# A change to a kernel

A Trainium2 kernel in raw Bass. Each change is traced through the code before it is run; then its result is given, and at the end why.

## The inputs

From the reference program:

~~~python
D_MODEL = 1024
BATCH = 1
SEQ = 512
DEPTH = 1
DEC_BATCH = 8
DEC_SEQ = 1
PAST_LEN = 4096
PAGE_SIZE = 128
W_SCONV = D_MODEL
K_SCONV = 3
W_CCONV = D_MODEL
K_CCONV = 31
D_IN_ALL = 3 * W_SCONV + 2 * W_CCONV + 2 * D_MODEL
N_EXPERTS = 64
TOP_K = 8
N_GROUPS = 8
TOPK_GROUPS = 4
D_EXPERT = D_MODEL // 4
D_SHARED = D_EXPERT
ROUTED_SCALE = 2.5
RMS_EPS = 1e-6
LN_EPS = 1e-5
kernel_name = "hybrid_gconv_conformer_moe_step"
_drawn_inputs = setup_inputs
def setup_inputs(seed: int = 0) -> dict:
    key = jax.random.key(seed)
    ks = list(jax.random.split(key, 40))
    nrm = lambda k, shape, s: jax.random.normal(k, shape, jnp.float32) * s
    L, D, E, F = DEPTH, D_MODEL, N_EXPERTS, D_EXPERT
    return {
        'x_prompt': nrm(ks[0], (BATCH, SEQ, D), 1.0),
        'x_sample': nrm(ks[1], (DEC_BATCH, DEC_SEQ, D), 1.0),
        'state_sconv': nrm(ks[2], (L, DEC_BATCH, K_SCONV - 1, W_SCONV), 1.0),
        'state_cconv': nrm(ks[3], (L, DEC_BATCH, K_CCONV - 1, W_CCONV), 0.5),
        'c_prompt': nrm(ks[4], (BATCH, D), 1.0),
        'c_sample': nrm(ks[5], (DEC_BATCH, D), 1.0),
        'w_ada': nrm(ks[6], (L, D, 6 * D), 0.5 * D ** -0.5),
        'b_ada': nrm(ks[7], (L, 6 * D), 0.02),
        'g_pre1': 1.0 + nrm(ks[8], (L, D), 0.02),
        'g_post1': 1.0 + nrm(ks[9], (L, D), 0.02),
        'g_pre2': 1.0 + nrm(ks[10], (L, D), 0.02),
        'g_post2': 1.0 + nrm(ks[11], (L, D), 0.02),
        'w_in': nrm(ks[12], (L, D, D_IN_ALL), D ** -0.5),
        'w_sconv': nrm(ks[13], (L, K_SCONV, W_SCONV), K_SCONV ** -0.5),
        'w_out_a': nrm(ks[14], (L, W_SCONV, D), W_SCONV ** -0.5),
        'w_cconv': nrm(ks[15], (L, K_CCONV, W_CCONV), K_CCONV ** -0.5),
        'b_cconv': nrm(ks[16], (L, W_CCONV), 0.02),
        'ln_g': 1.0 + nrm(ks[17], (L, W_CCONV), 0.02),
        'ln_b': nrm(ks[18], (L, W_CCONV), 0.02),
        'w_out_b': nrm(ks[19], (L, W_CCONV, D), W_CCONV ** -0.5),
        'b_out_b': nrm(ks[20], (L, D), 0.02),
        'w_o': nrm(ks[21], (L, D, D), D ** -0.5),
        'w_router': nrm(ks[22], (L, D, E), D ** -0.5),
        'e_bias': nrm(ks[23], (L, E), 0.01),
        'w1': nrm(ks[24], (L, E, D, F), D ** -0.5),
        'w3': nrm(ks[25], (L, E, D, F), D ** -0.5),
        'w2': nrm(ks[26], (L, E, F, D), F ** -0.5),
        'ws1': nrm(ks[27], (L, D, D_SHARED), D ** -0.5),
        'ws3': nrm(ks[28], (L, D, D_SHARED), D ** -0.5),
        'ws2': nrm(ks[29], (L, D_SHARED, D), D_SHARED ** -0.5),
    }
def setup_inputs(seed=0):
    import zlib
    import numpy as np
    out = dict(_drawn_inputs(seed))
    spreads = {}
    factors = {'g_post1': 3.122, 'g_post2': 8.0, 'ln_g': 5.758}
    for name, (base, spread) in spreads.items():
        noise = np.random.default_rng([zlib.crc32(name.encode()), seed]).standard_normal(out[name].shape)
        drawn = base * np.exp(spread * noise) if base else spread * noise
        out[name] = __import__('jax').numpy.asarray(drawn.astype(out[name].dtype))
    for name, factor in factors.items():
        out[name] = (out[name] * factor).astype(out[name].dtype)
    return out
~~~

## The kernel

This version passes the check below. Parts that the changes do not touch are left out, as marked.

~~~python
from contextlib import ExitStack
import concourse.bass as bass
from concourse import mybir
F32 = mybir.dt.float32
F32R = mybir.dt.float32r
F16 = mybir.dt.float16
I32 = mybir.dt.int32
U32 = mybir.dt.uint32
ALU = mybir.AluOpType
ACT = mybir.ActivationFunctionType
AX = mybir.AxisListType
ds = bass.ds
P = 128
# ... lines 14 to 23 left out
):
    D = x_prompt.shape[2]
    NP = x_prompt.shape[1]
    NS = x_sample.shape[0]
    T = NP + NS
# ... lines 29 to 31 left out
    E, FE = w1.shape[1], w1.shape[3]
    TT = (T + P - 1) // P
    LAST = T - (TT - 1) * P
    TOPK, NG, TOPG = 8, 8, 4
    EG = E // NG
    NSEQ = NS + 1
    STRIP = P // 2
    STRIPS = (T * TOPK + E * (STRIP - 1)) // STRIP
    STEPS = (STRIPS + 3) // 4 * 2
    JOBS = STEPS + 2
    FT = FE // P
    assert T % 2 == 0 and FT == 2 and C == 8 and LAST == NS and E == 64 and NP % P == 0
# ... lines 44 to 48 left out
    with ctx:
# ... lines 50 to 55 left out
        R = C * T
# ... lines 57 to 69 left out
        act5 = sb("act5", [P, 5 * R])
# ... lines 71 to 91 left out
        x_stok = va_flat[0:NS, 0:D]
# ... lines 93 to 104 left out
        hflat = act5[:, R:2 * R]
        yb = hflat[:, 2 * D:4 * D].rearrange("p (b d) -> p b d", b=2)
        gmat = hflat[:, 0:D].rearrange("p (b i h m) -> p b i h m", b=4, i=TT - 1, h=2)
# ... lines 108 to 125 left out
        def slot_part(s_, a, n):
            if s_ < RING:
                return ring[:, s_, a:a + n]
            a += (s_ - RING) * SLOT + 2 * R
            return act5[:, a:a + n]
        def blocks(t):
            return t.rearrange("p (b d) -> p b d", b=4)
        YF = 4 * D
        y_first = [blocks(t) for t in (xflat[:, 0:YF], slot_part(5, 0, YF), slot_part(0, 0, YF), slot_part(1, 0, YF))]
        y_last = [blocks(t) for t in (slot_part(2, 0, YF), slot_part(3, 0, YF), slot_part(4, 0, YF), xflat[:, 0:YF])]
        ws2_back = slot_part(5, YF, 2 * D).rearrange("p (k n) -> p k n", k=FT)
        x1b = [slot_part(0, YF, D), slot_part(0, YF + D, D), slot_part(1, YF, D), slot_part(1, YF + D, D), slot_part(2, YF, D)]
        G2, G2s = slot_part(2, YF + D, D), slot_part(3, YF, D)[0:NS, :]
        ysmp = slot_part(3, YF + D, D)[0:NS * TOPK, :]
        outb = [yb[:, 0, :], yb[:, 1, :], hflat[:, D:2 * D]]
        ident = sb("ident", [P, P])
        avg = sb("avg", [P, P])
        upper = sb("upper", [P, P], F16)
        ones16 = sb("ones16", [P, P], F16)
        firstrow = sb("firstrow", [NSEQ, P])
        CG = 4
        fold = sb("fold", [P, NSEQ])
# ... lines 148 to 154 left out
        stB = act5[:, 4 * R + 2 * D:4 * R + 2 * D + C * NS * (KC - 1)].rearrange("p (c n) -> p c n", c=C)
        assert 2 * D + C * NS * (KC - 1) <= R
        wide_n = [KC - 1 + NP, NS * KC, KS - 1 + NP, NS * KS, NS * KC]
# ... lines 158 to 161 left out
        glus, us, tmps = (cbuf(n).rearrange("p (s k) -> p s k", s=NS) for n in (1, 3, 4))
# ... lines 163 to 185 left out
        smp = sb("smp", [P, C, NS])
# ... lines 187 to 198 left out
        rowT = sb("rowT", [P, JOBS], I32)
        table = sb("table", [1, 5, E], I32)
        first_at, steps_of, used_by, half_of, few = (table[:, n, :] for n in range(5))
        gidx = sb("gidx", [P, 6], I32)
# ... lines 203 to 208 stand in the diff
        bms = sb("bms", [P, NS])
        gpart = rs[:, 256:384].rearrange("p (n k) -> p n k", k=4)
        gcol, gpart_s, gcol_s, gmat_s = rs[:, 384:416], rs[0:NS * TOPK, 416:420], rs[0:NS * TOPK, 420:421], rs[0:NS * TOPK, 424:424 + NS]
        ps = ctx.enter_context(nc.psum_tensor("ps", [P, 8, 512], F32))
# ... lines 213 to 219 left out
        spill = sem("spill")
# ... lines 221 to 225 left out
        names = ("w_hi w_lo ada_row arow_done ada_T h_dve va_hi_act va_lo_pool h_lo_dve cv_lo_dve m_lo_dve sg_done ain_done acs_done abs_done glu_done ada2_done u_done v_done va_done "
                 "pa_chain pool_chain "
                 "vecs_pe vecs_act cT_pe cT_act xT_pe xT_act xs_pe xs_act xsq_act xstat_pe xrt_act stB_pe stB_act csilu_act "
                 "s1_dve xn_dve h_act h_s_dve tails_pe tailrows_act p2_dve "
                 "mean_pe cen_dve lrt_act ln_dve s_act x1_dve x1n_dve h2_act h2_s_dve logits_pe "
                 "lt_act score0_dve score_s_act mask_dve rank_pe idx_dve table_dve late_chain t_dve "
# ... lines 232 to 238 stand in the diff
        xg_in = sem("xg_in")
# ... lines 240 to 249 stand in the diff
            return ap.rearrange("p c t -> p (c t)")
        half = [(0, HT), (HT, T)]
        block = ctx.enter_context(nc.Block())
        @block.sync
        def _(sp):
# ... lines 255 to 260 left out
            def passed():
                sp.sem_inc(S["passed"], 1)
            with sp.Fori(0, C // 2) as it:
                def ada_chunk(s):
                    chunk = sp.snap(it * 1024 + (s * 512 + 2 * D), min_val=2 * D, max_val=6 * D - 512)
                    sp.wait_ge(S["ada_row"], it * 2 + (s + 4))
                    passed()
                    sp.dma_start(ada_w[2], w_ada[0, :, ds(chunk, 512)].rearrange("(k p) n -> p k n", p=P)
                                 ).then_inc(w_late, 16)
                for jj in range(2):
                    j = it * 2 + jj
                    for i, a in enumerate((4, 3, 0, 2, 1, 5, 6)):
# ... lines 273 to 275 left out
                        passed()
# ... lines 277 to 315 left out
            def refill(e, before, u):
                slot = (u + 1) % DEEP
                steps = sp.value_load(used_by[0:1, ds(before, 1)], min_val=1, max_val=STEPS)
                sp.wait_ge(S["ex3"], steps)
                passed()
                up_weights(e, slot)
                sp.wait_ge(S["ex_y"], steps + 1)
                passed()
# ... lines 324 to 329 left out
            def slot_free(e):
                steps = sp.value_load(used_by[0:1, e:e + 1], min_val=1, max_val=STEPS)
                sp.wait_ge(S["ex_y"], steps + 1)
                passed()
# ... lines 334 to 336 left out
            def tile_rows(dst, i, h, landed):
                at = i * P * TOPK + h * P * TOPK // 2
                sp.dma_start(dst[i], y_rows[at:at + P * TOPK // 2, :].rearrange("(b p) d -> p b d", p=P)).then_inc(landed, 16)
            sp.wait_ge(spill, 16 * TT)
            slot_free(E - 6)
            sp.dma_start(ws2_back, w_src(ws2, 0, D)).then_inc(w_late, 16)
            slot_free(E - 5)
# ... lines 344 to 353 stand in the diff
            x1_back(2)
            x1_back(3)
            tile_rows(y_first, 3, 1, y_first_in)
            slot_free(E - 3)
# ... lines 358 to 371 stand in the diff
                dst = y_prompt[0, i * P:(i + 1) * P, :] if i < TT - 1 else y_sample.rearrange("n a d -> (n a) d")
                sp.dma_start(dst, outb[n % 3][0:P if i < TT - 1 else LAST, :]).then_inc(tile_out[n % 3], 16)
            sp.wait_ge(out_done, 16 * 6)
            for b in range(3):
                sp.wait_ge(tile_out[b], 16 * (2 if b < TT - 3 else 1))
        @block.gpsimd
        def _(pool):
            n_step = [0]
            def link(ins):
                n_step[0] += 1
                ins.then_inc(pool_step, 1)
                pool.wait_ge(pool_step, n_step[0])
            for n in ("glu_done", "u_done", "va_done", "acs_done", "abs_done", "ain_done", "ada2_done", "v_done",
                      "m_done", "t_cp", "ex_yd", "ex_y"):
                pool.sem_inc(S[n], 1)
            pool.sem_inc(S["w_lo"], NU)
            pool.sem_inc(S["g_done"], 2)
            pool.sem_inc(S["m_chain"], 4)
            pool.sem_inc(S["yb_free"], 3)
            link(pool.memset(ident[:, :], 0.0))
            pool.affine_select(out=ident[:, :], in_=ident[:, :], compare_op=ALU.not_equal, fill=1.0, base=0,
# ... lines 393 to 419 left out
            for dst, pattern, base in ((kv[:, 0:TT - 1, :], [[half_rows, TT - 1], [half_rows, 2], [1, 4]], -half_rows),
                                       (kv[:, TT - 1, :], [[NS * TOPK // 2, 2], [1, 4]], (TT - 2) * half_rows)):
# ... lines 422 to 438 left out
            with pool.Fori(0, C // 2) as it:
                for jj in range(2):
                    j = it * 2 + jj
                    for i in range(NU):
                        f = NU * jj + i
                        split_lo(it * 14 + (f + 2), (i + 2) % NU, f % 2)
                        if i == 3:
# ... lines 446 to 450 left out
                            pool.tensor_copy(us[:, :, 0:KS - 1],
                                             vecs[:, V_SA:V_SA + 128].rearrange("p (n k c) -> p n k c", n=NS, c=C)[:, :, :, ds(j, 1)]
# ... lines 453 to 483 left out
            def wait_here():
                pool.sem_inc(S["passed"], 1)
            def gather(p, u):
                pool.tensor_copy(gidx[:, u:u + 1], idxT[:, ds(p, 1)]).then_inc(S["gcopy"], 1)
                pool.wait_ge(S["gcopy"], p + 1)
# ... lines 489 to 492 left out
            def scatter(p, u):
                pool.wait_ge(S["ex_yd"], p + 3)
                pool.tensor_copy(sidx[:, u:u + 1], rowT[:, ds(p, 1)]).then_inc(S["scopy"], 1)
                pool.wait_ge(S["scopy"], p + 1)
                wait_here()
                pool.indirect_dma_start(out=y_rows, out_offset=bass.IndirectOffsetOnAxis(ap=sidx[:, u:u + 1], axis=0),
                                        in_=yb[:, u, :], in_offset=None,
                                        bounds_check=last_y, oob_is_err=False).then_inc(y_out[u], 16)
            def rows_gone(u, gone):
                pool.wait_ge(y_out[u], gone)
                pool.sem_inc(S["yb_free"], 1)
            def step(it, u, gone, first=False):
# ... lines 505 to 509 left out
                if not first or p > 2:
                    rows_gone(1 - u, gone + 16 * u)
# ... lines 512 to 514 left out
            more = pool.value_load(few[0:1, 1:2], min_val=E // 4 - 2, max_val=STEPS // 2 - 2)
# ... lines 516 to 518 left out
            with pool.Fori(0, more) as it:
                for u in range(2):
                    step(it + 2, u, it * 16 + 16)
            odd = pool.value_load(few[0:1, 3:4], min_val=0, max_val=1)
            with pool.If(odd > 0):
                p = more * 2 + 4
                pool.wait_ge(S["exT"], p * 2 + 2)
                gather(p + 1, 1)
                scatter(p - 2, 0)
# ... lines 528 to 546 stand in the diff
                ins.then_inc(S[name], 1)
            act.dma_start(c_tok[0:1, :], c_prompt).then_inc(crow_in, 16)
            act.dma_start(c_tok[1:NSEQ, :], c_sample).then_inc(crow_in, 16)
            act.dma_start(x_stok, x_sample.rearrange("n a d -> (n a) d")).then_inc(crow_in, 16)
            for base, n, t in ((V_ADA, 48, b_ada.rearrange("l (r c) -> (l r) c", c=P)),
# ... lines 552 to 567 left out
            for c in range(C):
                act.wait_ge(S["xT_pe"], c + 1)
                mark(act.activation(xT[:, c, 0:NP], ps[:, c % 4, 0:NP], ACT.Copy), "xT_act")
            act.wait_ge(S["xs_pe"], 1)
            mark(act.activation(xT[:, :, NP:T], ps[:, 5, 0:C * NS].rearrange("p (c s) -> p c s", c=C), ACT.Copy), "xs_act")
            act.wait_ge(crow_in, 48)
            mark(act.activation(c_tok, c_tok, ACT.Silu), "csilu_act")
            act.wait_ge(S["xs_act"], 1)
            for c in range(C):
                mark(act.activation(hT[:, c, :], xT[:, c, :], ACT.Square), "xsq_act")
            act.wait_ge(S["cT_pe"], 1)
            act.wait_ge(consts, 12)
            mark(act.activation(scT[:, :, 0:NSEQ], ps[:, 4, 0:C * NSEQ].rearrange("p (c s) -> p c s", c=C), ACT.Copy), "cT_act")
            act.wait_ge(S["xstat_pe"], 1)
            for h, (a, b) in enumerate(half):
                mark(act.activation(rs[:, a:b], ps[:, 6 + h, 0:HT], ACT.Sqrt, bias=eps[:, 0:1]), "xrt_act")
            for q in range(4):
                act.wait_ge(S["ada_row"], q + 1)
                mark(act.activation(arow[:, q * 512:(q + 1) * 512], ps[:, q, :], ACT.Copy), "arow_done")
            act.wait_ge(S["vecs_pe"], 1)
            mark(act.activation(vecs[:, 0:NV], ps[:, 5, 0:NV], ACT.Copy), "vecs_act")
# ... lines 589 to 593 left out
            for c in range(C):
                act.wait_ge(S["h_dve"], c + 1)
                mark(act.activation(h_hi[:, c, 0:NP], hT[:, c, 0:NP], ACT.Copy), "h_act")
            W2 = NS * (KC - 1)
            for q in range(4):
                act.wait_ge(S["stB_pe"], q + 1)
                mark(act.activation(stB[:, 2 * q:2 * q + 2, :].rearrange("p c n -> p (c n)"), ps[:, 4 + q, 0:2 * W2],
# ... lines 601 to 614 left out
            with act.Fori(0, C // 2) as it:
                for jj in range(2):
                    j = it * 2 + jj
                    for i in range(NU):
# ... lines 619 to 625 left out
                        elif i == 2:
# ... lines 627 to 630 left out
                            act.activation(tail[:, ds(j, 1), KC - 1:KC - 1 + NS].rearrange("p a n -> p (a n)"),
# ... lines 632 to 649 left out
            def preload(func):
                act.activation(red[:, 3:4], eps[:, 0:1], func)
# ... lines 652 to 659 left out
            def silu(j):
# ... lines 661 to 664 left out
                mark(ins, "s_act")
# ... lines 666 to 675 left out
            for h, (a, b) in enumerate(half):
                mark(act.activation(rs[:, a:b], ps[:, 6 + h, 0:HT], ACT.Sqrt, bias=eps[:, 1:2]), "lrt_act")
# ... lines 678 to 688 left out
            mark(act.activation(tailrows[:, :], ps[0:48, 6:8, :].rearrange("p b n -> p (b n)"), ACT.Copy), "tailrows_act")
            act.wait_ge(S["tails_pe"], 2)
            mark(act.activation(grow, ps[0:NSEQ, 4:6, :].rearrange("p b n -> p (b n)"), ACT.Copy), "tailrows_act")
# ... lines 692 to 695 left out
            act.dma_start(new_cconv_s[0, :, KC - 2, :], tailrows[KC - 1:KC - 1 + NS, :]).then_inc(out_done, 16)
# ... lines 697 to 713 left out
            for h, (a, b) in enumerate(half):
                mark(act.activation(rs[:, a:b], ps[:, 6 + h, 0:HT], ACT.Sqrt, bias=eps[:, 0:1]), "lrt_act")
# ... lines 716 to 720 left out
            for h, (a, b) in enumerate(half):
                mark(act.activation(rs[:, a:b], ps[:, 4 + h, 0:HT], ACT.Sqrt, bias=eps[:, 0:1]), "lrt_act")
# ... lines 723 to 731 left out
            for c in range(C - 2):
                act.wait_ge(S["x1n_dve"], c + 1)
                mark(act.activation(hT[:, c, 0:NP], hT[:, c, 0:NP], ACT.Identity, bias=ada[:, 3, c, 0:1],
                                    scale=s1[:, c, 0:1]), "h2_act")
            act.wait_ge(S["logits_pe"], 1)
            for h, (a, b) in enumerate(half):
                mark(act.activation(sg[:, a:b], ps[:, 4 + h, 0:HT], ACT.Copy), "lt_act")
            act.wait_ge(S["logits_pe"], 2)
            act.wait_ge(S["score0_dve"], 1)
            mark(act.activation(score[:, 0:TT - 1, :], ps[:, 6, 0:(TT - 1) * E].rearrange("p (i e) -> p i e", e=E), ACT.Sigmoid), "score_s_act")
# ... lines 742 to 786 left out
            def evict(p, u):
                act.wait_ge(S["ex_y"], p + 1)
                act.wait_ge(S["yb_free"], p + 1)
                act.activation(yb[:, 1 - u, :], ps[:, 4:6, :].rearrange("p b n -> p (b n)"), ACT.Copy).then_inc(S["ex_yd"], 1)
# ... lines 791 to 806 left out
            with act.If(odd > 0):
                one_pass(pairs * 2, 0)
                evict(pairs * 2 + 1, 1)
                act.sem_inc(S["passed"], 1)
            with act.If(odd < 1):
                evict(pairs * 2, 0)
                act.sem_inc(S["passed"], 1)
            preload(ACT.Sqrt)
            for n in range(TT):
                rows, f = (P if order[n] < TT - 1 else LAST), bank_of[n]
                act.wait_ge(S["stat_mm"], 3 * C + n + 1)
                act.activation(sflat[0:rows, 0:D], ps[0:rows, f:f + 2, :].rearrange("p b n -> p (b n)"), ACT.Square,
                               accum_out=nrm[0:rows, 0, n:n + 1]).then_inc(S["fin_sq"], 1)
                act.wait_ge(S["fin_sq"], n + 1)
                act.activation(nrm[0:rows, 1, n:n + 1], nrm[0:rows, 0, n:n + 1], ACT.Sqrt, bias=eps[0:rows, 0:1], scale=1.0 / D).then_inc(S["fin_rt"], 1)
        @block.vector
        def _(dve):
            counts = {}
            def link(ins, name=None, wait=True):
                key = name or "dve_step"
                counts[key] = counts.get(key, 0) + 1
                ins.then_inc(S[name] if name else dve_step, 1)
                if wait:
                    dve.wait_ge(S[name] if name else dve_step, counts[key])
            tt, ts, stt = dve.tensor_tensor, dve.tensor_scalar, dve.scalar_tensor_tensor
# ... lines 832 to 834 left out
            link(dve.tensor_reduce(m4[:, :], ident[:, :].rearrange("p (m k) -> p k m", k=4), AX.X, ALU.add), wait=False)
            link(dve.tensor_reduce(bm[:, :], ident[:, :].rearrange("p (m k) -> p m k", k=4), AX.X, ALU.add))
            link(dve.tensor_reduce(bms[:, :], bm[:, 0:2 * NS].rearrange("p (h t) -> p t h", h=2), AX.X, ALU.add), wait=False)
            dve.wait_ge(S["xrt_act"], 2)
            link(dve.reciprocal(rs[:, :], rs[:, :]))
            for c in range(C):
                link(tt(hT[:, c, :], xT[:, c, :], rs[:, :], ALU.mult), "xn_dve", wait=False)
# ... lines 842 to 851 left out
            for c in range(C + 2):
                if c < C:
                    ts(hT[:, c, 0:NP], hT[:, c, 0:NP], s1[:, c, 0:1], ada[:, 0, c, 0:1], ALU.mult, ALU.add).then_inc(S["h_dve"], 1)
# ... lines 855 to 862 left out
            with dve.Fori(0, C // 2) as it:
                for jj in range(2):
# ... lines 865 to 878 left out
                    chain(dve.tensor_copy(glus[:, :, 0:KC - 1], at(stB[:, ds(j, 1), :]).rearrange("p (n k) -> p n k", n=NS)))
# ... lines 880 to 885 left out
                    chain(ts(acc[0], glu[:, 0:NP], vecs[:, ds(j + V_WC, 1)], vecs[:, ds(j + V_BC, 1)], ALU.mult, ALU.add))
                    chain(ts(acc[1], glu[:, 1:1 + NP], vecs[:, ds(j + (V_WC + 8), 1)], None, ALU.mult))
                    for k in range(2, KC):
                        chain(stt(out=acc[k % 2] if k != KC - 2 else cvj, in0=glu[:, k:k + NP], scalar=vecs[:, ds(j + (V_WC + 8 * k), 1)], in1=acc[k % 2],
                                  op0=ALU.mult, op1=ALU.add))
                        if k == 4:
                            chain(tt(tmps[:, :, :], glus[:, :, :], wk.to_broadcast([P, NS, KC]), ALU.mult))
                        elif k == 6:
                            chain(dve.tensor_reduce(smp[:, 0, :], tmps[:, :, :], AX.X, ALU.add))
                        elif k == 8:
                            chain(ts(at(cv[:, ds(j, 1), NP:T]), smp[:, 0, :], vecs[:, ds(j + V_BC, 1)], None, ALU.add))
                        elif k == 16:
                            dve.wait_ge(S["u_done"], j + 2)
                            dve.wait_ge(S["va_done"], j + 1)
                            chain(ts(vv[:, 0:NP], up[:, 0:NP], vecs[:, ds(j + V_SC, 1)], None, ALU.mult))
# ... lines 901 to 904 left out
                        elif k == 22:
                            chain(tt(tmps[:, :, 0:KS], us[:, :, :], ws.to_broadcast([P, NS, KS]), ALU.mult))
                        elif k == 24:
                            dve.tensor_reduce(vv[:, NP:T], tmps[:, :, 0:KS], AX.X, ALU.add).then_inc(S["v_done"], 1)
# ... lines 909 to 936 left out
            for j in range(C):
                link(tt(cv[:, j, :], cv[:, j, :], rs[:, :], ALU.mult), "ln_dve", wait=False)
# ... lines 939 to 963 left out
            tt(fold2, ident[:, 0:E], ident[:, E:2 * E], ALU.add).then_inc(S["p2_dve"], 1)
# ... lines 965 to 970 left out
            link(tt(tT[:, :, NP:T], smp[:, :, :], rs[:, NP:T].unsqueeze(1).to_broadcast([P, C, NS]), ALU.mult))
# ... lines 972 to 980 left out
            link(tt(smp[:, :, :], xT[:, :, NP:T], rs[:, NP:T].unsqueeze(1).to_broadcast([P, C, NS]), ALU.mult))
            link(tt(smp[:, :, :], smp[:, :, :], s1[:, :, 1:NSEQ], ALU.mult))
            link(tt(hT[:, :, NP:T], smp[:, :, :], ada[:, 3, :, 1:NSEQ], ALU.add), "h2_s_dve")
            for c in range(C):
                link(tt(hT[:, c, 0:NP], xT[:, c, 0:NP], rs[:, 0:NP], ALU.mult), "x1n_dve", wait=False)
            dve.wait_ge(S["x1n_dve"], C)
            for c in range(C - 2, C):
                ts(hT[:, c, 0:NP], hT[:, c, 0:NP], s1[:, c, 0:1], ada[:, 3, c, 0:1], ALU.mult, ALU.add).then_inc(S["h2_dve"], 1)
# ... lines 989 to 996 left out
            first_strip = red[:, 0:1]
# ... lines 998 to 1001 left out
            gs, g8, gi, gm, gneg, t8, wk8, wsum, wk9, val8 = (s8(n) for n in range(10))
# ... lines 1003 to 1006 left out
            for i in range(TT):
                for q in range(NG):
                    link(dve.max(out=top[:, q, 8 * i:8 * i + 8], in_=sel[:, i, q * EG:(q + 1) * EG]),
                         wait=(i == TT - 1 and q == NG - 1))
            tops = top[:, :, 0:8 * TT].rearrange("p q (i r) -> p i q r", r=8)
            link(tt(gs, tops[:, :, :, 0], tops[:, :, :, 1], ALU.add))
            for i in range(TT):
                link(dve.max(out=g8[:, i, :], in_=gs[:, i, :]), wait=(i == TT - 1))
            link(dve.memset(g8[:, :, TOPG:8], -2 * NEG))
            for i in range(TT):
                link(dve.match_replace(out=gm[:, i, :], in_to_replace=g8[:, i, :], in_values=gs[:, i, :], imm_value=2 * NEG),
                     wait=(i == TT - 1))
            link(ts(gneg, gm, 1.5 * NEG, NEG, ALU.is_gt, ALU.mult))
            link(tt(selm.rearrange("p i (g q) -> p (i g) q", g=NG), sel.rearrange("p i (g q) -> p (i g) q", g=NG),
                    bc(gneg.rearrange("p i g -> p (i g)"), EG), ALU.add))
            for i in range(TT):
                link(dve.max(out=t8[:, i, :], in_=selm[:, i, :]), wait=(i == TT - 1))
            for i in range(TT):
                link(dve.match_replace(out=repl[:, i, :], in_to_replace=t8[:, i, :], in_values=selm[:, i, :], imm_value=2 * NEG),
                     wait=(i == TT - 1))
# ... lines 1027 to 1032 left out
            link(ts(strip_i, cnt_ps, STRIP - 1.0, None, ALU.add))
            link(ts(strip_i, strip_i, 6, None, ALU.logical_shift_right))
            link(ts(strips, strip_i, 1.0, float(STRIP), ALU.max, ALU.mult))
# ... lines 1036 to 1039 left out
            for i in range(TT):
                link(dve.max(out=val8[:, i, :], in_=place_of[:, i, :]), wait=(i == TT - 1))
            link(ts(place, val8, -1.0, None, ALU.add))
            link(ts(row_i, place, P - 1, None, ALU.bitwise_and))
            link(dve.tensor_copy(g8, row_i))
            link(ts(row_i, place, 7, None, ALU.logical_shift_right))
            link(dve.tensor_copy(gi, row_i))
            for i in range(TT):
                if i >= 2:
                    dve.wait_ge(S["token_act"], i - 1)
                    dve.wait_ge(S["turn_pool"], i - 1)
# ... lines 1051 to 1057 stand in the diff
            link(ts(idxT[:, :], ps[:, 7, 0:JOBS], -1.0, None, ALU.add), "idx_dve")
            unused = sel.rearrange("p i e -> p (i e)")[:, 0:JOBS]
            link(ts(unused, ps[:, 7, 0:JOBS], 0.5, 1e6, ALU.is_lt, ALU.mult), wait=False)
            link(ts(half_of, incl[0:1, :], 1.0 / STRIP, None, ALU.mult), wait=False)
            link(ts(used_by, incl[0:1, :], 1.0 / STRIP, 1.0, ALU.mult, ALU.add), wait=False)
            link(ts(few, incl[0:1, E - 1:E].to_broadcast([1, E]), 1.0 / STRIP, 1.0, ALU.mult, ALU.add))
            link(ts(half_of, half_of, 1, None, ALU.logical_shift_right), wait=False)
            link(ts(used_by, used_by, 1, None, ALU.logical_shift_right), wait=False)
            link(ts(few, few, 1, None, ALU.logical_shift_right))
            link(ts(few[:, 0:2], few[:, 0:2], 1, None, ALU.logical_shift_right))
            link(ts(few[:, 3:4], few[:, 3:4], 1, None, ALU.bitwise_and), wait=False)
            link(ts(few[:, 1:2], few[:, 1:2], -2.0, None, ALU.add), wait=False)
            link(dve.tensor_copy(steps_of[:, 0:1], half_of[:, 0:1]), wait=False)
            link(tt(steps_of[:, 1:E - 1], half_of[:, 1:E - 1], half_of[:, 0:E - 2], ALU.subtract), wait=False)
            link(tt(steps_of[:, E - 1:E], few[:, 2:3], half_of[:, E - 2:E - 1], ALU.subtract), wait=False)
            link(stt(out=unused, in0=ps[:, 7, 0:JOBS], scalar=float(TOPK // 2), in1=unused, op0=ALU.mult, op1=ALU.add))
            link(stt(out=rowT[:, :], in0=ps[:, 7, JOBS:2 * JOBS], scalar=float(P * TOPK // 2 - TOPK // 2), in1=unused, op0=ALU.add, op1=ALU.add), wait=False)
            dve.wait_ge(S["es_pe"], 1)
            turn_of, beyond = strip_i[0:1, :], below[0:1, :]
            first = ps[0:1, 6, 3 * P:4 * P].rearrange("a (p two) -> a p two", two=2)[:, :, 0]
            link(ts(turn_of, first, 1.0, 43.0, ALU.add, ALU.mult))
            link(ts(turn_of, turn_of, 8, None, ALU.logical_shift_right))
            link(stt(out=beyond, in0=turn_of, scalar=-float(DEEP), in1=first, op0=ALU.mult, op1=ALU.add))
# ... lines 1081 to 1090 stand in the diff
            def token_tile(i, u):
                n = [(0, 3)[u]]
                eight = wsum[:, 1, :]
                def chain(ins, wait=True):
                    n[0] += 1
                    ins.then_inc(S["late_chain"], 1)
                    if wait:
# ... lines 1098 to 1104 left out
                if u == 0:
                    chain(tt(eq, of_all(place_of), bc(at(val8), E), ALU.is_equal))
                    chain(tt(eqm, eq, of_all(score), ALU.mult))
                    chain(dve.tensor_reduce(eight, eqm, AX.X, ALU.add), wait=False)
                else:
                    chain(dve.tensor_reduce(wsum[:, 0, 0:1], eight, AX.X, ALU.add))
                    chain(dve.reciprocal(wsum[:, 0, 1:2], wsum[:, 0, 0:1]))
                    chain(tt(eight, eight, wsum[:, 0, 1:2].to_broadcast([P, TOPK]), ALU.mult))
                    chain(ts(at(gates), eight, ROUTED_SCALE, None, ALU.mult), wait=False)
# ... lines 1114 to 1117 left out
            pairs = dve.value_load(few[0:1, 0:1], min_val=E // 4, max_val=STEPS // 2)
            odd = dve.value_load(few[0:1, 3:4], min_val=0, max_val=1)
# ... lines 1120 to 1126 left out
            with dve.Fori(0, pairs) as it:
                for u in range(2):
                    p = it * 2 + u
                    with dve.If(it < TT):
                        tile = dve.snap(tile_no, min_val=0, max_val=TT - 1)
# ... lines 1132 to 1135 left out
            with dve.If(odd > 0):
                one_pass(pairs * 2)
                dve.sem_inc(S["passed"], 1)
            dve.wait_ge(S["gp_pe"], 1)
            link(tt(gpart, ps[:, 3, 0:P].rearrange("p (n k) -> p n k", k=4), m4[:, :].unsqueeze(1).to_broadcast([P, P // 4, 4]), ALU.mult))
            link(dve.tensor_reduce(gcol, gpart, AX.X, ALU.add))
            link(tt(gmat.rearrange("p b i h m -> p (b i h) m"), bc(gcol, P // 4), bm[:, :].unsqueeze(1).to_broadcast([P, P // 4, P // 4]), ALU.mult), "gm_dve", wait=False)
            link(tt(gpart_s, ps[0:NS * TOPK, 2, 0:4], m4[0:NS * TOPK, :], ALU.mult))
            link(dve.tensor_reduce(gcol_s, gpart_s, AX.X, ALU.add))
            link(ts(gmat_s, bms[0:NS * TOPK, :], gcol_s, None, ALU.mult), "gm_dve")
            for n in range(TT):
                i, f = order[n], bank_of[n]
                rows = P if i < TT - 1 else LAST
                buf, r = outb[n % 3][0:rows, :], nrm[0:rows, 1, n:n + 1]
# ... lines 1150 to 1156 left out
                stt(out=buf, in0=ps[0:rows, f:f + 2, :].rearrange("p b n -> p (b n)"), scalar=r, in1=(G2 if i < TT - 1 else G2s)[0:rows, :],
                    op0=ALU.mult, op1=ALU.mult).then_inc(S["yacc"], 1)
                dve.wait_ge(S["yacc"], n + 1)
                tt(buf, buf, x1b[i][0:rows, :], ALU.add).then_inc(S["fin_out"], 1)
        @block.tensor
        def _(pe):
            def mark(ins, name):
                ins.then_inc(S[name], 1)
            mm, tr = pe.matmul, pe.transpose
            pe.wait_ge(consts, 12)
            pe.wait_ge(x_in, 16)
            for c in range(C):
                if c >= 4:
                    pe.wait_ge(S["xT_act"], c - 4 + 1)
                for i in range(TT - 1):
                    ins = tr(ps[:, c % 4, i * P:(i + 1) * P], x_tok[:, i, c * P:(c + 1) * P], ident[:, :])
                mark(ins, "xT_pe")
            pe.wait_ge(crow_in, 48)
            for c in range(C):
                ins = tr(ps[:, 5, c * NS:(c + 1) * NS], x_stok[:, c * P:(c + 1) * P], ident[0:NS, 0:NS])
            mark(ins, "xs_pe")
            pe.wait_ge(S["csilu_act"], 1)
            for c in range(C):
                ins = tr(ps[:, 4, c * NSEQ:(c + 1) * NSEQ], c_tok[:, c * P:(c + 1) * P], ident[0:NSEQ, 0:NSEQ])
            mark(ins, "cT_pe")
            def stat(bank, src, c):
                for h, (a, b) in enumerate(half):
                    ins = mm(ps[:, bank + h, 0:HT], avg[:, :], src[:, a:b], start=(c == 0), stop=(c == C - 1))
# ... lines 1185 to 1188 left out
            mark(ins, "xstat_pe")
            def conditioning(w, bank):
                for k in range(C):
                    at = k % CG * (P // CG)
                    ins = mm(ps[at:at + P // CG, bank, :], scT[:, k, :], w[:, k, :], start=(k < CG), stop=(k >= C - CG))
# ... lines 1194 to 1201 left out
            tr(ps[:, 5, 0:128], vrow, ident[:, :])
            for a in range(2):
                tr(ps[:, 5, 128 + 124 * a:128 + 124 * (a + 1)], wcrow[:, a, :], ident[0:124, 0:124])
            tr(ps[:, 5, 376:504], sarow, ident[:, :])
            mark(tr(ps[:, 5, 504:512], p2row, ident[0:C, 0:C]), "vecs_pe")
            for q in range(4):
                pe.wait_ge(S["arow_done"], q + 1)
                for n in range(4 * q, 4 * q + 4):
                    ins = mm(ps[:, 4, n * NSEQ:(n + 1) * NSEQ], arow[:, n * P:(n + 1) * P], fold[:, :], start=True, stop=True)
            mark(ins, "ada_T")
# ... lines 1212 to 1214 left out
            W2 = NS * (KC - 1)
            for q in range(4):
                for c in range(2 * q, 2 * q + 2):
                    for a in range(2):
                        at = (c % 2) * W2 + a * 120
                        ins = tr(ps[:, 4 + q, at:at + 120], sbrow[:, a, c * P:(c + 1) * P], ident[0:120, 0:120])
                mark(ins, "stB_pe")
            def product(bank, w, src):
                for h, (a, b) in enumerate(half):
                    for k in range(C):
                        ins = mm(ps[:, bank + h, 0:HT], w[:, k, :], src[:, k, a:b], start=(k == 0), stop=(k == C - 1))
                return ins
            def split_product(n, b, bank, hi, lo, as_they_come=None):
                pe.wait_ge(S["w_lo"], n + NU + 1)
                for h, (p, q) in enumerate(half):
                    for k in range(C):
                        if as_they_come and h == 0:
                            pe.wait_ge(S[as_they_come], k + 1)
                        mm(ps[:, bank + h, 0:HT], wsplit[:, b, 0, k, :], hi[:, k, p:q], start=(k == 0), stop=False)
                        mm(ps[:, bank + h, 0:HT], wsplit[:, b, 0, k, :], lo[:, k, p:q], start=False, stop=False)
                        ins = mm(ps[:, bank + h, 0:HT], wsplit[:, b, 1, k, :], hi[:, k, p:q], start=False, stop=(k == C - 1))
# ... lines 1236 to 1240 left out
            def ada_turn(s, rows):
                pe.wait_ge(S["arow_done"], rows)
                for n in range(4):
                    at = (4 * s + n) * NSEQ
                    ins = mm(ps[:, 5, at:at + NSEQ], arow[:, n * P:(n + 1) * P], fold[:, :], start=True, stop=True)
# ... lines 1246 to 1268 left out
            for j in range(C):
                pe.wait_ge(S["g_done"] if j < 2 else S["m_done"], 17 + j if j < 2 else j)
                split_product(56 + j, j % 2, 2 * (j % 2), va_hi, va_lo, "va_lo_pool" if j == 0 else None)
                if j == 0:
# ... lines 1273 to 1275 left out
                    mark(ins, "mean_pe")
# ... lines 1277 to 1280 left out
                elif j == 5:
                    pe.wait_ge(S["lrt_act"], 2)
                    for c in range(C):
                        ins = tr(ps[0:48, 6 + c // 4, (c % 4) * P:(c % 4 + 1) * P], tail[:, c, :], ident[:, :])
                    mark(ins, "tails_pe")
                    for c in range(C):
                        ins = tr(ps[0:NSEQ, 4 + c // 4, (c % 4) * P:(c % 4 + 1) * P], ada[:, 5, c, :], ident[:, :])
                    mark(ins, "tails_pe")
# ... lines 1289 to 1309 left out
            for i in range(TT):
# ... lines 1311 to 1316 left out
                for c in range(C):
                    ins = tr(ps[0:n, b + c // 4, (c % 4) * P:(c % 4 + 1) * P], xT[:, c, i * P:i * P + n], ident[:, :])
# ... lines 1319 to 1321 left out
            for k in range(C):
# ... lines 1323 to 1326 left out
                for h, (a, b) in enumerate(half):
                    at = k % 2 * E
                    ins = mm(ps[at:at + E, 4 + h, 0:HT], wr[:, k, :], hT[:, k, a:b], start=(k < 2), stop=(k >= C - 2))
            mark(ins, "logits_pe")
# ... lines 1331 to 1333 left out
            for i in range(TT):
                n = P if i < TT - 1 else LAST
                ins = mm(ps[0:n, 6, i * E:(i + 1) * E], sg[:, i * P:i * P + n], fold2, start=True, stop=True)
            mark(ins, "logits_pe")
            def h2_T(i):
# ... lines 1339 to 1341 left out
                for c in range(C):
                    ins = tr(ps[0:n, 4 + c // 4, (c % 4) * P:(c % 4 + 1) * P], hT[:, c, i * P:i * P + n], ident[:, :])
                ins.then_inc(S["hx_T"], 1)
            def shared_up(f, m, h):
                w = ws13[:, m].rearrange("p (k n) -> p k n", k=C)[:, :, f * P:(f + 1) * P]
                a, b = half[h]
                for k in range(C):
                    ins = mm(ps[:, 2 * m + h, 0:HT], w[:, k, :], hT[:, k, a:b], start=(k == 0), stop=(k == C - 1))
# ... lines 1350 to 1359 left out
            for i in range(TT):
                for q in range(i):
                    mm(ps[:, 6, i * E:(i + 1) * E], ones16[:, :], mask16[:, q, :], start=(q == 0), stop=False)
                mm(ps[:, 6, i * E:(i + 1) * E], upper[:, :], mask16[:, i, :], start=(i == 0), stop=True)
            for i in range(TT):
                ins = mm(ps[:, 6, RE:RE + E], ones16[:, :], mask16[:, i, :], start=(i == 0), stop=(i == TT - 1))
            mark(ins, "rank_pe")
# ... lines 1367 to 1374 left out
            for i in range(TT):
                pe.wait_ge(S["idx_ab"], i + 1)
                pe.wait_ge(S["token_act"], i + 1)
                pe.wait_ge(S["turn_pool"], i + 1)
                for k in range(TOPK):
                    ins = mm(ps[:, 7, 0:2 * JOBS], oneA[:, i, k, :], oneB[:, i, k, :, :].rearrange("p a n -> p (a n)"), start=(i == 0 and k == 0),
# ... lines 1381 to 1387 stand in the diff
            shared_up(1, 1, 1)
            pe.wait_ge(S["sh_ev"], 3)
            def rows_T(h):
                v = xg.rearrange("s (m c) -> s c m", c=C)
                for c in range(4 * h, 4 * h + 4):
                    ins = tr(ps[:, h, (c % 4) * P:(c % 4 + 1) * P], v[:, c, :], ident[:, :])
                return ins
            def up_product(bank, w):
                for k in range(C):
                    for a in range(2):
                        ins = mm(ps[a * STRIP:(a + 1) * STRIP, bank, 0:FE], xe[:, k, a * STRIP:(a + 1) * STRIP], w[a][:, k, :],
                                 start=(k == 0), stop=(k == C - 1))
                return ins
            def act_T(f):
                return tr(ps[:, 6 + f, 0:P], eact[:, f * P:(f + 1) * P], ident[:, :])
            def down_products(w, k):
                for h in range(2):
                    for a in range(2):
                        ins = mm(ps[a * STRIP:(a + 1) * STRIP, 4 + h, :], eactT[:, k, a * STRIP:(a + 1) * STRIP],
                                 w[a][:, k, h * 512:(h + 1) * 512], start=(k == 0), stop=(k == FT - 1))
                return ins
            pe.wait_ge(xg_in, 16)
            rows_T(0).then_inc(S["exT"], 1)
# ... lines 1411 to 1416 stand in the diff
                slot = (u + 1) % DEEP
                steps = pe.value_load(steps_of[0:1, ds(e, 1)], min_val=0, max_val=STEPS)
                pe.wait_ge(w_big[slot], turn * 32 + (48 if slot < RING else 32))
                pe.wait_ge(w2_in[slot], turn * 16 + 16)
                with pe.If(steps > 0):
                    with pe.Fori(0, steps) as n:
                        p = pe.snap(at_step, min_val=0, max_val=STEPS - 1)
                        at_slot = pe.value_load(first_at[0:1, ds(p, 1)], min_val=0, max_val=slot_at[DEEP - 1])
# ... lines 1425 to 1437 left out
                        pe.wait_ge(S["ex_yd"], p + 2)
# ... lines 1439 to 1441 left out
                        down_products(down, 1).then_inc(S["ex_y"], 1)
# ... lines 1443 to 1448 left out
            passes = pe.value_load(few[0:1, 2:3], min_val=E // 2, max_val=STEPS)
            def shared_down(n):
                i, f = order[n], bank_of[n]
                rows = P if i < TT - 1 else LAST
                for h in range(2):
                    for k in range(FT):
                        mm(ps[0:rows, f + h, :], scr[:, 2 + k, i * P:i * P + rows], ws2_back[:, k, h * 512:(h + 1) * 512],
                           start=(k == 0), stop=False)
            def gated_rows(n, h, src):
                i, f = order[n], bank_of[n]
                for c in range(2):
                    for b in range(4):
# ... lines 1461 to 1469 stand in the diff
            pe.wait_ge(S["late_chain"], LA * TT)
            for b in range(4):
                mm(ps[:, 3, 32 * b:32 * b + 32], spread[:, b * P:(b + 1) * P],
                   gates[:, 0:TT - 1, :].rearrange("p i k -> p (i k)"), start=True, stop=True)
            for h in range(2):
                ins = mm(ps[32 * h:32 * h + 32, 2, 0:4], spread[0:NS, 0:4 * NS],
# ... lines 1476 to 1503 stand in the diff
def kernel(**inputs):
    import numpy as _np
    import concourse.bacc as _bacc
    from concourse import mybir as _mybir
# ... lines 1508 to 1520 left out
    return tuple(r.results[0][f"out_{i}_dram"] for i in range(len(shapes)))
~~~

## The check

Each version is built for the chip and then run in the instruction-level simulator with its race detector on. The run must end, and the outputs must be finite and agree with the reference within bounds. A version can fail by a data race, a semaphore race, a deadlock, NaN or inf, wrong values, a read of memory that it has not written, or a refusal by the build. The simulator fills memory that was never written with NaN and refuses most reads of bytes that still belong to an earlier tile. The race detector takes semaphore waits and drains, with what follows from them, as order. Queue order serves between TensorE's matmuls and transposes, except in the row-tile case below; on another engine it does not order a compute instruction's write after an earlier compute instruction's read, whatever the distance. It also counts as data races, when nothing orders them, two engines on one PSUM bank and 32-partition quadrant, reads included; two matmuls from different row tiles of one tiling mode into one bank and quadrant; and two Pool instructions in which different Q7 cores both read or both write the same 16 partitions, the cores being counted from each operand's start partition. A wait on an engine's compute instruction covers its earlier compute instructions. Most reads of SBUF or PSUM bytes last written under another tensor's name are refused, padding included.

## Change 1, to the kernel above

~~~diff
--- before.py
+++ after.py
@@ -203,6 +203,7 @@
         sidx = sb("sidx", [P, 6], I32)
         red = sb("red", [P, 4])
         nrm = sb("nrm", [P, 2, TT])
+        last_of = nrm[:, :, :].rearrange("p a n -> p (a n)")[:, 0:1 + TT]
         kv = sb("kv", [P, TT, TOPK])
         m4 = sb("m4", [P, 4])
         bm = sb("bm", [P, P // 4])
@@ -232,7 +233,7 @@
                  "g_done m_done m_chain t_cp stat_mm sqd idx_ab idx_mm hx_T hx_done "
                  "gp_pe gm_dve early_dve early_pe x1t_T x1t_done x1t_dve h2_dve oneE_dve token_act turn_pool sh_mm sh_ev sh_act "
                  "exT xe_act xe_dve ex1 ex3 ex_sil ex_mul exA ea_act "
-                 "ex_y ex_yd gcopy scopy passed yb_free es_dve es_pe y_there "
+                 "ex_y ex_yd gcopy scopy passed yb_free es_dve es_pe "
                  "yacc fin_sq fin_rt fin_out").split()
         S = {n: sem(n) for n in names}
         rows_out = [sem(f"rows_out{b}") for b in range(2)]
@@ -240,10 +241,10 @@
         y_out = [sem(f"y_out{b}") for b in range(2)]
         y_first_in = sem("y_first_in")
         y_last_in = [sem(f"y_last_in{b}") for b in range(TT - 1)]
+        order = tuple(range(TT))
         tile_out = [sem(f"tile_out{b}") for b in range(3)]
         g2_out, g2_in = sem("g2_out"), sem("g2_in")
-        order = (TT - 1,) + tuple(range(TT - 1))
-        bank_of = (4, 6, 0, 2, 6)
+        bank_of = (6, 0, 2, 4, 6)
         smp_in = sem("smp_in")
         LA = 7
         def flat(ap):
@@ -344,10 +345,12 @@
             x1_back(0)
             x1_back(1)
             sp.wait_ge(S["late_chain"], LA * TT)
-            sp.wait_ge(S["early_dve"], 1)
-            passes_gone = sp.value_load(few[0:1, 4:5], min_val=4, max_val=STEPS + 3)
-            sp.wait_ge(S["yb_free"], passes_gone)
-            passed()
+            sp.wait_ge(S["early_dve"], 2)
+            def rows_there(n):
+                passes_gone = sp.value_load(few[0:1, 4 + n:5 + n], min_val=4, max_val=STEPS + 3)
+                sp.wait_ge(S["yb_free"], passes_gone)
+                passed()
+            rows_there(0)
             for i in range(3):
                 tile_rows(y_first, i, 1, y_first_in)
             slot_free(E - 4)
@@ -358,14 +361,20 @@
             x1_back(TT - 1)
             sp.wait_ge(g2_out, 16)
             sp.dma_start(G2, g2_rows[0:1, :].to_broadcast([P, D])).then_inc(g2_in, 16)
+            rows_there(1)
+            tile_rows(y_last, 0, 0, y_last_in[0])
             slot_free(E - 2)
             sp.dma_start(G2s, g2_rows[1:NSEQ, :]).then_inc(g2_in, 16)
-            sp.wait_ge(S["y_there"], 1)
+            rows_there(2)
+            tile_rows(y_last, 1, 0, y_last_in[1])
+            rows_there(3)
+            slot_free(E - 1)
+            tile_rows(y_last, 2, 0, y_last_in[2])
+            rows_there(4)
+            sp.wait_ge(S["early_pe"], 1)
+            tile_rows(y_last, 3, 0, y_last_in[3])
+            rows_there(TT)
             sp.dma_start(ysmp, y_rows[NP * TOPK:T * TOPK, :]).then_inc(smp_in, 16)
-            for i in range(TT - 1):
-                if i == 3:
-                    sp.wait_ge(S["early_pe"], 1)
-                tile_rows(y_last, i, 0, y_last_in[i])
             for n in range(TT):
                 i = order[n]
                 sp.wait_ge(S["fin_out"], n + 1)
@@ -528,19 +537,20 @@
                 rows_gone(1, more * 16 + 16)
                 scatter(p - 1, 1)
                 rows_gone(0, more * 16 + 32)
+                rows_gone(1, more * 16 + 32)
                 scatter(p, 0)
                 pool.wait_ge(y_out[0], more * 16 + 48)
                 wait_here()
             with pool.If(odd < 1):
                 scatter(more * 2 + 2, 0)
                 rows_gone(1, more * 16 + 16)
+                rows_gone(0, more * 16 + 32)
                 scatter(more * 2 + 3, 1)
                 pool.wait_ge(y_out[0], more * 16 + 32)
                 wait_here()
             pool.wait_ge(y_out[1], more * 16 + 32)
             wait_here()
-            pool.sem_inc(S["yb_free"], 2)
-            pool.sem_inc(S["y_there"], 1)
+            pool.sem_inc(S["yb_free"], 1)
         @block.scalar
         def _(act):
             def mark(ins, name):
@@ -1051,7 +1061,8 @@
                 tt(oneEs[i % 2], iot[:, 0:JOBS].unsqueeze(1).to_broadcast([P, TOPK, JOBS]), bc(gi[:, i, :], JOBS), ALU.is_equal).then_inc(S["oneE_dve"], 1)
                 tt(oneA[:, i], iot[:, :].unsqueeze(1).to_broadcast([P, TOPK, P]), bc(g8[:, i, :], P), ALU.is_equal).then_inc(S["idx_ab"], 1)
             link(ts(below, incl, 1.0 / STRIP, slotid[:, 0:1], ALU.mult, ALU.is_le))
-            link(dve.tensor_reduce(red[:, 1:2], val8[:, :, 4], AX.X, ALU.max), wait=False)
+            link(dve.tensor_reduce(last_of[:, 0:1], val8[:, :, 4], AX.X, ALU.max), wait=False)
+            link(dve.tensor_copy(last_of[:, 1:1 + TT], val8[:, :, 0]), wait=False)
             link(dve.tensor_reduce(first_strip, below, AX.X, ALU.add))
             link(ts(first_strip, first_strip, E - 1.0, None, ALU.min), "es_dve")
             dve.wait_ge(S["idx_mm"], 1)
@@ -1081,10 +1092,11 @@
             link(ts(one64[0:1, :], beyond, RING - 1.5, 2.0 * R, ALU.is_gt, ALU.mult))
             link(ts(beyond, beyond, 1.0, float(SLOT), ALU.add, ALU.mult))
             link(tt(first_at, beyond, one64[0:1, :], ALU.add), "table_dve")
-            last_first = few[:, 4:5]
-            link(dve.tensor_reduce(red[0:1, 2:3], ps[0:1, 6, 0:P], AX.X, ALU.max))
-            link(ts(last_first, red[0:1, 2:3], 4.0 * P - 1.0, None, ALU.add))
-            link(ts(last_first, last_first, 7, None, ALU.logical_shift_right), wait=False)
+            link(dve.tensor_reduce(red[0:1 + TT, 2:3], ps[0:1 + TT, 6, 0:P], AX.X, ALU.max), "early_dve", wait=False)
+            dve.wait_ge(S["es_pe"], 2)
+            last_pass = few[:, 4:5 + TT]
+            link(ts(last_pass, ps[0:1, 6, P:P + 1 + TT], 4.0 * P - 1.0, None, ALU.add))
+            link(ts(last_pass, last_pass, 7, None, ALU.logical_shift_right), wait=False)
             link(dve.tensor_copy(spread.rearrange("p (c k) -> p c k", k=4), bc(ident[:, :], 4)), "early_dve")
             tile_no = dve.alloc_register("tile_no")
             dve.reg_mov(tile_no, 0)
@@ -1381,7 +1393,7 @@
                              stop=(i == TT - 1 and k == TOPK - 1))
             ins.then_inc(S["idx_mm"], 1)
             pe.wait_ge(S["es_dve"], 1)
-            mm(ps[0:1, 6, 0:P], red[:, 1:2], ident[:, :], start=True, stop=True)
+            mm(ps[0:1 + TT, 6, 0:P], last_of, ident[:, :], start=True, stop=True)
             mm(ps[0:1, 6, 3 * P:4 * P], red[:, 0:1], ident[:, :], start=True, stop=True).then_inc(S["es_pe"], 1)
             pe.wait_ge(S["sh_ev"], 2)
             shared_up(1, 1, 0)
@@ -1411,6 +1423,8 @@
             rows_T(1).then_inc(S["exT"], 1)
             pe.wait_ge(S["sh_ev"], 4)
             pe.wait_ge(S["early_dve"], 1)
+            mm(ps[0:1, 6, P:P + 1 + TT], red[0:1 + TT, 2:3], ident[0:1 + TT, 0:1 + TT], start=True, stop=True).then_inc(S["es_pe"], 1)
+            pe.wait_ge(S["early_dve"], 2)
             at_step = pe.alloc_register("step_pe")
             pe.reg_mov(at_step, 0)
             def expert(e, u, turn):
@@ -1461,9 +1475,6 @@
                         ins = mm(ps[32 * b:32 * b + 32, f + c, :], gmat[:, b, i, h, :], src[i][:, b, c * 512:(c + 1) * 512],
                                  start=False, stop=(h == 0))
                 return ins
-            def first_sums(n):
-                pe.wait_ge(y_first_in, 16 * (TT - 1))
-                return gated_rows(n, 1, y_first)
             def last_sums(n):
                 pe.wait_ge(y_last_in[order[n]], 16)
                 mark(gated_rows(n, 0, y_last), "stat_mm")
@@ -1476,28 +1487,27 @@
                          gates[0:NS, TT - 1, 4 * h:4 * h + 4], start=True, stop=True)
             mark(ins, "gp_pe")
             pe.wait_ge(w_late, 16 * C + 48)
-            shared_down(1)
+            shared_down(0)
+            pe.wait_ge(S["gm_dve"], 2)
+            pe.wait_ge(y_first_in, 16 * (TT - 1))
+            mark(gated_rows(0, 1, y_first), "early_pe")
             pe.wait_ge(S["xe_act"], passes + 1)
             pe.wait_ge(S["xe_dve"], passes + 1)
-            shared_down(2)
-            pe.wait_ge(S["gm_dve"], 2)
-            mark(first_sums(1), "early_pe")
+            shared_down(1)
+            last_sums(0)
+            gated_rows(1, 1, y_first)
             pe.wait_ge(S["ex_yd"], passes + 2)
-            shared_down(0)
-            first_sums(2)
+            for n in range(2, TT - 1):
+                shared_down(n)
+                last_sums(n - 1)
+                gated_rows(n, 1, y_first)
+            pe.wait_ge(S["yacc"], 1)
+            shared_down(TT - 1)
+            last_sums(TT - 2)
             pe.wait_ge(smp_in, 16)
             for c in range(2):
-                ins = mm(ps[0:NS, 4 + c, :], gmat_s, ysmp[:, c * 512:(c + 1) * 512], start=False, stop=True)
+                ins = mm(ps[0:NS, bank_of[TT - 1] + c, :], gmat_s, ysmp[:, c * 512:(c + 1) * 512], start=False, stop=True)
             mark(ins, "stat_mm")
-            last_sums(1)
-            shared_down(3)
-            last_sums(2)
-            first_sums(3)
-            last_sums(3)
-            pe.wait_ge(S["yacc"], 2)
-            shared_down(4)
-            first_sums(4)
-            last_sums(4)
 _INS = ['x_prompt', 'x_sample', 'state_sconv', 'state_cconv', 'c_prompt', 'c_sample', 'w_ada', 'b_ada',
         'g_pre1', 'g_post1', 'g_pre2', 'g_post2', 'w_in', 'w_sconv', 'w_out_a', 'w_cconv', 'b_cconv', 'ln_g', 'ln_b',
         'w_out_b', 'b_out_b', 'w_o', 'w_router', 'e_bias', 'w1', 'w3', 'w2', 'ws1', 'ws3', 'ws2']
~~~

### Trace

1. Diff, in order.
- `last_of`: columns 0:6 of `nrm` ([P,2,5], ten floats).
- `y_there` removed.
- `order` becomes (0,1,2,3,4); `bank_of` becomes (6,0,2,4,6).
- SP: `early_dve` 2; `rows_there(n)` reads `few[4+n]` and waits on `yb_free`; `y_last` loads move earlier; `ysmp` moves last.
- Pool tail: one more `rows_gone` per branch, final `yb_free` increment 2 to 1.
- DVE: fills `last_of`; reduces six PSUM rows into `red[0:6,2:3]`; waits `es_pe` 2; six values go to `few[4:10]`.
- PE: M=6 matmul into bank 6; a second one into `ps[0:1,6,P:P+6]`; tail reordered, `first_sums` removed.

2. Sizes. T=520, TT=5, LAST=8, STRIPS=(4160+4032)//64=128, STEPS=131//4*2=64. R=4160. `few` has 64 columns, so 4:10 fits. `nrm` is next written by ACT's `accum_out`, after `stat_mm` 3C+1, which PE raises long after it read `last_of`. No overlap in time.

3. Who fills `last_of` before PE reads it? The two writes carry wait=False, but the next `link` waits on a later `dve_step` count, and `es_dve` follows it. PE's `wait_ge(S["es_dve"], 1)` covers both. `dve.max` writes `val8` on all 128 partitions for every tile, so the K=128 matmul meets no unwritten lane.

4. Arithmetic. out[m,n]=last_of[n,m]; the reduction gives a column of six maxima. The second matmul has K=6, M=1, N=6 and `ident[0:6,0:6]`, turning the column into a row on partition 0. Shapes are legal, and multiplying by 1 is what the earlier matmul did. (v+511)>>7 gives 4 at v=128 and 5 at v=129, i.e. ceil(v/128)+3. A real place has v>=1, so the `value_load` range 4..67 holds.

5. Bank 6 conflict? DVE reads `first` and rows 0:6, then increments `early_dve`; PE waits for 1 before writing. DVE reads the result after `es_pe` 2, and PE waits `early_dve` 2 before the experts' `act_T` uses bank 6. The Trainium skill's PSUM page says two engines must stay apart by bank and quadrant; these four waits do that. The start=True clears bits only, with no open accumulation there.

6. Deadlock around `es_pe` 2? DVE now stops until PE passes `xg_in` 16, `rows_T(0)`, `rows_T(1)` and `sh_ev` 4. The first gather needs `idx_dve` material, issued earlier on DVE. Who raises the fourth `sh_ev` is left out. The visible DVE lines between `es_pe` 1 and `early_dve` 2 contain no `sh_ev`; if it came from DVE after that, a hang would follow. Nothing printed shows this.

7. `early_dve` counts: tensor_reduce makes 1, tensor_copy makes 2 and waits 2. The wait=False shift of `last_pass` precedes it on DVE, so SP's wait for 2 covers it. The in-place shift follows a linked add.

8. Pool tail, odd, p=2m+4. `rows_gone(1,16m+16)` is pass 2m+1; `rows_gone(0,16m+32)` pass 2m+2; the new `rows_gone(1,16m+32)` is pass 2m+3, the (m+2)th on `y_out[1]`. Then `scatter(p,0)`, final waits 48 and 32, one increment. Total 3+p+1=passes+3. ACT's evict(p+1) needs `yb_free` p+2=3+(p-1), met before that scatter.

9. Even: pass 2m+1 at 16m+16 on u=1, pass 2m+2 at 16m+32 on u=0, then scatter 2m+3 and one final increment. The total is 2m+7=passes+3, matching `rows_there`'s formula. Nothing waits for a count never reached.

10. Slots. Expert e lives in slot (e+1)%6 by the 43/256 table: 58 in 5, 59 in 0, 60 in 1, 61 in 2, 62 in 3, 63 in 4. `y_last[0]` (slot 2) follows `slot_free(E-3)`, `y_last[1]` (slot 3) `slot_free(E-2)`, `y_last[2]` (slot 4) `slot_free(E-1)`. `y_last[3]` on `xflat` follows `early_pe`, raised after `gated_rows(0,1,y_first)`, the reader of `y_first[0]`. `ysmp` in slot 3 comes after all.

11. Does each load see finished rows? Half 0 of tile i holds its top four places, bounded by `val8[:,i,0]`; `rows_there(1+i)` reads exactly that maximum, and `rows_there(TT)` covers tile 4.

12. PE tail. n=0: shared, first, last on banks 6/7. n=1 on 0/1 after `xe_act` and `xe_dve`. n=2 on 2/3 after `gm_dve` 2, the DVE reader of banks 2 and 3. n=3 on 4/5 after `ex_yd` passes+2. n=4 on 6/7 after `yacc` 1, raised by the DVE read of tile 0; ACT's square precedes it through the root that `r` needs, if left-out lines wait on `fin_rt`. Each tile goes shared, first, last; the last one shared, then `ysmp` with stop=True. `stat_mm` receives five marks in order 0..4.

13. `outb[0]` and `outb[1]` are `yb[:,0]` and `yb[:,1]`, which scatters read. Formerly tile n=0 needed `smp_in`, hence `y_there`, hence every scatter. Now n=0 needs `y_last_in[0]` instead, hence `rows_there(1)`, the last pass holding a row of tile 0. Is the final scatter covered? ACT's evictions are, since its square comes later in its queue and raises a later semaphore. The scatter's read is covered only if tile 0 (for `yb[:,0]`) or tile 0/1 (for `yb[:,1]`) reaches the last pass using that buffer.

14. By hand: about 65 rows go to expert 63, and tile 0's about 16 come first in it. With one strip, tile 0 is in the last pass and is covered. With two strips and an even strip total, both lie in the last pass and are covered. With two strips and an odd total, the last strip stands alone without tiles 0 or 1; then the DVE write into `yb` at n=0 or n=1 has no printed order after that scatter. This needs roughly one draw in four, and seven left-out DVE lines before the `stt` may hold a wait.

15. SP's end: `tile_out` waits are 32, 32, 16 for n%3 counts 2, 2, 1. That agrees.

16. Weighing. Counts, banks, slots and pass formulas all close. The riskiest new access is the DVE write of `outb[0]` over `yb`, closed on most routings by `rows_there(1)` reaching the final passes; a data race is the foremost alternative, a hang through `sh_ev` second. The forecast leans to a pass with real doubt.

Verdict before the run: it passes the check (chance of passing: 60 in 100).

### Result

The version failed with a data race.

~~~text
RaceCondition: Single-core race (core 0)
WRITE(act5) without proper synchronization with prior op READ(act5) that updates y_out0 to 400, but this WRITE only waited on y_out0 >= 384. The prior op is SDMA packets on SWDGE queue 0 (qPoolDynamic) engines 0,1,2,3,4,5,6,7,8,9,10,11,12,13,14,15 (#98 on engine 0).
Prior Instruction I-1275 :  PL DMACopy out=[dt.float32@y_rows_set:[[1024, 4160], [1, 1024]]] in=[dt.float32@act5_set+6208:[[20800, 128], [1, 1024]], dt.int32@sidx_set:[[6, 128], [1, 1]], R[Pool_last_y]] queue=qPoolDynamic mode=Copy oob_is_err=False cce_op=AluOpType.bypass single_packet=False ant_dge_precooked=False  update:S[y_out0]+=16
Current Instruction I-3673 : DVE TensorScalarPtr wait:S[spill]>=160 out=[dt.float32@act5_set+6208:[[20800, 128], [1, 1024]]] in=[dt.float32@ps_set+3072:[[4096, 128], [1, 1024]], dt.float32@nrm_set+5:[[10, 128], [1, 1]], dt.float32@ring_set+17408:[[24576, 128], [1, 1024]]] op0=AluOpType.mult reverse0=False op1=AluOpType.mult reverse1=False apply_transpose=False is_tensor_scalar_addr=False is_scalar_tensor_tensor=True is_tensor_tensor_scan=False negate_second_output=False  update:S[yacc]++1
~~~

## Trying a fix

Steps 13 and 14 found it: `act5`+6208 is R+2D, so `outb[0]` is `yb[:, 0]`. DVE's n=0 `stt` overwrites it ordered only after `y_out0` 384, while the last scatter reading it brings 400. The same gap threatens `outb[1]`; one wait for all scatters mends both.

~~~diff
--- before.py
+++ after.py
@@ -1160,4 +1160,8 @@
                 rows = P if i < TT - 1 else LAST
                 buf, r = outb[n % 3][0:rows, :], nrm[0:rows, 1, n:n + 1]
+                if n == 0:
+                    all_passes = dve.value_load(few[0:1, 2:3], min_val=E // 2, max_val=STEPS)
+                    dve.wait_ge(S["yb_free"], all_passes + 3)
+                    dve.sem_inc(S["passed"], 1)
                 dve.wait_ge(S["fin_rt"], n + 1)
                 link(dve.reciprocal(r, r))
~~~

Pool's last `yb_free` increment makes exactly passes+3, after its final waits on both `y_out` semaphores, so DVE's wait orders every scatter before either buffer is written. The early loads and PE sums stay. Pool needs nothing from DVE's final loop, so a new deadlock looks unlikely. The remaining risk is another early write, such as ACT's `sflat`, whose place is not printed, or a fault that the first one hid. A pass is likely. Chance of passing: 80 in 100.

The patched version passed the check.

The pass confirms that DVE's wait for `yb_free` at passes + 3 closes the fault; the patched version was not run on a chip. The wait stands before n=0, so the earlier loads and PE sums stay, but no tile's output now overlaps the last scatters. `outb[1]` is covered too; its part was never tested alone, and its wait could stand at n=1. The `sflat` risk did not show.

## Why change 1 failed

The Trainium skill's DMA page decides the case: only the full completion count shows that a DMA has finished. An earlier count on the same semaphore says nothing of the last scatter's read.

The old kernel finished the sample tile first, behind `smp_in` and `y_there`, which Pool raised after both final `y_out` waits. The change moved that tile last and left tile 0's write behind `rows_there(0)`, `rows_there(1)` and ACT's evictions, which together do not reach the last scatter on every routing.

A chip could be harmed: the scatter may send overwritten rows to `y_rows`, which later tiles sum.

The trace in hindsight. Steps 13 and 14 found the exact pair. Step 16 kept a data race as the foremost alternative but bet against it: "closed on most routings by `rows_there(1)` reaching the final passes". Order that depends on routing is no order, and this input met the exception.

The printed code sufficed to show that the printed order depends on routing, though not which routing this input draws. "Roughly one draw in four" is given without its working. Step 14 also leaned on left-out lines before the `stt` that "may hold a wait"; the one that the patch's context prints waits for `fin_rt`, which ACT raises and which does not cover the last scatter. The removed `y_there` chain was the only printed order that held on every routing.

The counts of steps 8 and 9 survive a recount: both branches end at passes + 3, raised only after both final `y_out` waits. That is why the patched version can wait on it. The message's 400 does not settle the branch: it fits the odd one with `more` = 22 (22·16 + 48) and the even one with `more` = 23 (23·16 + 32).

To carry over. When one wait for all scatters is split into per-tile waits, list every buffer that the finished tiles overwrite and check that the waits before each overwrite cover that buffer's last DMA read, on every routing, not only the rows the tile reads.
